# A change to a kernel

A Trainium2 kernel in raw Bass. Each change is traced through the code before it is run; then its result is given, and at the end why.

## The inputs

From the reference program:

~~~python
D_MODEL = 1024
BATCH = 1
SEQ = 1024
DEPTH = 1
DA_HEADS = 4
DA_HALF = 64
DA_VDIM = 2 * DA_HALF
DA_WIDTH = DA_HEADS * DA_VDIM
ROPE_THETA = 500000.0
ROPE_DIM = DA_HALF // 4
QBLK = 128
RET_HEADS = 4
RET_KDIM = 128
RET_VDIM = 128
RET_WIDTH = RET_HEADS * RET_VDIM
RET_THETA = 10000.0
RCHUNK = 128
SPLIT_SIZES = [DA_WIDTH, DA_WIDTH, DA_WIDTH,
               RET_HEADS * RET_KDIM, RET_HEADS * RET_KDIM, RET_WIDTH, RET_WIDTH,
               D_MODEL, D_MODEL]
IN_COLS = sum(SPLIT_SIZES)
N_GROUPS = 4
EXPERTS_PER_GROUP = 8
N_EXPERTS = N_GROUPS * EXPERTS_PER_GROUP
TOP_K = 2
EXPERT_FF = 512
MOE_BLOCK = 128
EPS = 1e-6
kernel_name = "hybrid_diffattn_retention_hiermoe"
_drawn_inputs = setup_inputs
def setup_inputs(seed: int = 0) -> dict:
    key = jax.random.key(seed)
    ks = jax.random.split(key, 24)
    nrm = lambda k, shape, fan: jax.random.normal(k, shape, jnp.float32) * fan ** -0.5
    gain = lambda k, shape: 1.0 + 0.02 * jax.random.normal(k, shape, jnp.float32)
    L = DEPTH
    x = jax.random.normal(ks[0], (BATCH, SEQ, D_MODEL), jnp.float32)
    offsets = jax.random.randint(ks[1], (BATCH, 1), 0, 1024, jnp.int32)
    positions = (offsets + jnp.arange(SEQ, dtype=jnp.int32)[None, :]).astype(jnp.int32)
    return {
        "x": x,
        "positions": positions,
        "norm1_g": gain(ks[2], (L, D_MODEL)),
        "w_in": nrm(ks[3], (L, D_MODEL, IN_COLS), D_MODEL),
        "q_norm_g": gain(ks[4], (L, DA_HALF)),
        "k_norm_g": gain(ks[5], (L, DA_HALF)),
        "lambda_q1": 0.1 * jax.random.normal(ks[6], (L, DA_HALF), jnp.float32),
        "lambda_k1": 0.1 * jax.random.normal(ks[7], (L, DA_HALF), jnp.float32),
        "lambda_q2": 0.1 * jax.random.normal(ks[8], (L, DA_HALF), jnp.float32),
        "lambda_k2": 0.1 * jax.random.normal(ks[9], (L, DA_HALF), jnp.float32),
        "diff_subln_g": gain(ks[10], (L, DA_VDIM)),
        "ret_gn_g": gain(ks[11], (L, RET_WIDTH)),
        "ret_gn_b": 0.02 * jax.random.normal(ks[12], (L, RET_WIDTH), jnp.float32),
        "w_branch_a": nrm(ks[13], (L, DA_WIDTH, D_MODEL), DA_WIDTH),
        "w_branch_b": nrm(ks[14], (L, RET_WIDTH, D_MODEL), RET_WIDTH),
        "w_out": nrm(ks[15], (L, D_MODEL, D_MODEL), D_MODEL),
        "norm2_g": gain(ks[16], (L, D_MODEL)),
        "w_group_router": nrm(ks[17], (L, D_MODEL, N_GROUPS), D_MODEL),
        "b_group_router": 0.01 * jax.random.normal(ks[18], (L, N_GROUPS), jnp.float32),
        "w_expert_router": nrm(ks[19], (L, D_MODEL, N_EXPERTS), D_MODEL),
        "b_expert_router": 0.01 * jax.random.normal(ks[20], (L, N_EXPERTS), jnp.float32),
        "w_gate": nrm(ks[21], (L, N_EXPERTS, D_MODEL, EXPERT_FF), D_MODEL),
        "w_up": nrm(ks[22], (L, N_EXPERTS, D_MODEL, EXPERT_FF), D_MODEL),
        "w_down": nrm(ks[23], (L, N_EXPERTS, EXPERT_FF, D_MODEL), EXPERT_FF),
    }
def setup_inputs(seed=0):
    import zlib
    import numpy as np
    out = dict(_drawn_inputs(seed))
    spreads = {}
    factors = {'q_norm_g': 3.25,
     'k_norm_g': 2.864,
     'lambda_q1': 2.716,
     'lambda_k2': 7.36,
     'diff_subln_g': 9.941,
     'ret_gn_g': 15.885,
     'ret_gn_b': 15.703,
     'b_group_router': 12.827,
     'b_expert_router': 14.238,
     'norm2_g': 4.525}
    for name, (base, spread) in spreads.items():
        noise = np.random.default_rng([zlib.crc32(name.encode()), seed]).standard_normal(out[name].shape)
        drawn = base * np.exp(spread * noise) if base else spread * noise
        out[name] = __import__('jax').numpy.asarray(drawn.astype(out[name].dtype))
    for name, factor in factors.items():
        out[name] = (out[name] * factor).astype(out[name].dtype)
    return out
~~~

## The kernel

This version passes the check below. Parts that the changes do not touch are left out, as marked.

~~~python
from contextlib import ExitStack
import math
import numpy as np
import concourse.bass as bass
from concourse import mybir
ALU = mybir.AluOpType
ACT = mybir.ActivationFunctionType
AX_X = mybir.AxisListType.X
F32 = mybir.dt.float32
F32R = mybir.dt.float32r
I32 = mybir.dt.int32
BF16 = mybir.dt.bfloat16
DS = bass.ds
P = 128
EPS = 1e-6
BIG_NEG = -1.0e30
QA, KA, VA, QB, KB, VB, GB, GATE_A, GATE_B = 0, 512, 1024, 1536, 2048, 2560, 3072, 3584, 4608
N_TILES = 8
N_KD = 8
N_HEADS = 4
N_EXP = 32
LAM_INIT = 0.8 - 0.6 * math.exp(-0.3 * 0)
BLOCK = 128
MAX_BLOCKS = 8
FREE = 1
N_UNITS = 16
DMA = 16
# ... lines 28 to 41 left out
TWO_PI = (6.28125, 0.001934051513671875, 1.2556659146e-6)
# ... lines 43 to 48 left out
CONST_AT = {}
# ... lines 50 to 54 left out
LATE = CONST_AT["strict"][0]
# ... lines 56 to 82 left out
def decoder_layer(nc, T):
    with ExitStack() as ctx:
# ... lines 85 to 91 left out
        def sb(name, shape, dt=F32, at=None):
            size = int(np.prod(shape[1:])) * mybir.dt.size(dt)
            return nc.alloc_sbuf_tensor_at(name, shape, dt, offset=place(size) if at is None else at)
# ... lines 95 to 98 left out
        KIB = 1024
        consts = sb("consts", [P, LATE])
        consts_late = []
        def const(name, a=0, b=None):
            lo, hi = CONST_AT[name]
            if lo >= LATE:
                return consts_late[0][:, lo - LATE + a:(hi if b is None else lo + b) - LATE]
            return consts[:, lo + a:(hi if b is None else lo + b)]
        ident = const("ident")
        small = sb("small", [P, 64])
        subln_col = small[:, 8:9]
        subln_scaled = small[:, 9:10]
        lam = small[:, 10:11]
        lam_e = small[:, 12:14]
        lam_s = small[:, 14:16]
# ... lines 114 to 122 stand in the diff
        hTL = [sb(f"hTL{th}", [P, N_KD, 512], F32R, at=R_HT + th * 32 * KIB + 16 * KIB) for th in range(2)]
        wA_in = sb("wA_in", [P, N_KD, 384], F32, at=R_A)
        wAL = sb("wAL", [P, N_KD, 384], F32R, at=R_A)
        wAH = sb("wAH", [P, N_KD, 384], F32R, at=R_A + 12 * KIB)
        wB_in = sb("wB_in", [P, N_KD, 512], F32, at=R_B)
        wBL = sb("wBL", [P, N_KD, 512], F32R, at=R_B)
        wBH = sb("wBH", [P, N_KD, 512], F32R, at=R_B + 16 * KIB)
# ... lines 130 to 135 stand in the diff
        turns = sb("turns", [P, N_TILES, 72], F32, at=R_B + 12 * KIB)
        sin_t = sb("sin_t", [P, N_TILES, 72])
        cos_t = sb("cos_t", [P, N_TILES, 72])
        gain_cos = sb("gain_cos", [P, N_TILES, 2, 64])
# ... lines 140 to 157 left out
        stats = sb("stats", [P, 32])
# ... lines 159 to 171 left out
        g1_row = sb("g1_row", [P, 1024], F32, at=qkS_at + 4 * KIB)
# ... lines 173 to 176 left out
        onR = sb("onR", [P, 128])
        gatedR = sb("gatedR", [P, 128])
        bstat = sb("bstat", [P, 16])
# ... lines 180 to 235 left out
        before = sb("before", [P, 9, 32], F32R, at=late_at)
# ... lines 237 to 291 left out
        PROJ = [psum("proj0", [P, 512]), psum("proj1", [P, 512])]
        SC = psum("scores", [P, 2, 1024])
        TB = psum("turned", [P, 512])
        OB = psum("outs", [P, 512])
        x2_dram = nc.dram_tensor("x2_rows", (1024, 1024), F32, kind="Internal").ap()
        out_rows = T["out"][0]
        w_in_v = T["w_in"][0].rearrange("(k p) c -> p k c", p=P)
# ... lines 299 to 301 left out
        x_v = T["x"][0].rearrange("(i p) d -> p i d", p=P)
# ... lines 303 to 306 left out
        wd_v = T["w_down"][0].rearrange("e (p k) n -> e p (k n)", p=P)
        def bank(n):
            if n < 4:
                return SC[:, n // 2, (n % 2) * 512:(n % 2) * 512 + 512]
# ... lines 311 to 317 stand in the diff
            vA_done ssA_done msA_done rstdA_done gainA_done normA_done ropedA qkTA qkHA scored
            negged exped sums_used probs_done aT1 aT2 pv_done o_sq o_ms o_rstd oN_done
            oTA qkS_done vg_done tanh_done cosB sinB ropedB sg_done qkTB kv_done U_done
            st_done sT_done oB bn_step bn_r onR_done gate_step gated gTB wC_landed0
            wC_landed1 wC_high wC_low oT_high oT_low gates_done ys_done sig_tanh sig_mul merged_step
            wD_landed0 wD_landed1 wD_high wD_low mH mL d_done x2_done router_in wrg_done n2_sq n2_rstd x2T_done x2T_out lg_done logit_done masks_out
# ... lines 324 to 336 stand in the diff
            if s < 2 * N_TILES:
                return "AB"[s // N_TILES], s % N_TILES, s % N_TILES
            return "A", s - 2 * N_TILES, s - N_TILES
# ... lines 340 to 363 left out
        STARTS_FREE = """t_free ssA_done ropedB sg_done qkTA gated gTB U_done sT_done
# ... lines 365 to 386 stand in the diff
                for j, col in enumerate((QB, KB, VB, GB)):
                    sp.dma_start(wB_in[:, :, 128 * j:128 * j + 128],
                                 w_in_v[:, :, DS(h * 128 + col, 128)]).then_inc(S["wB_landed"], DMA)
# ... lines 390 to 406 left out
            def load_router():
# ... lines 408 to 411 left out
                sp.dma_start(g2_cols[:], T["norm2_g"][0].rearrange("(k p) -> p k", p=P),
                             allow_slow_non_contiguous=True).then_inc(S["router_in"], DMA)
# ... lines 414 to 490 left out
        def _(pe):
            pe.wait_ge(S["consts_in"], DMA)
            def turn_tile(i):
                pe.wait_ge(S["xn_done"], i + 1)
                if i >= 2:
                    pe.wait_ge(S["hL_done"], 2 * i)
                for half in range(2):
                    for k in range(4 * half, 4 * half + 4):
# ... lines 499 to 506 stand in the diff
                    if k == 0:
# ... lines 508 to 514 left out
            def head_steps(h, steps, more=True):
# ... lines 516 to 522 left out
                def project(s, ks):
                    unit, i, n = tiles_of(s, more)[0]
                    if unit is None:
                        first_gates((len(ks) + 1) // 2)
                        return
                    if ks[0] == 0:
                        last_unit, _, last_n = tile_at(s - 2)
                        if last_unit == "A":
                            pe.wait_ge(S["gainA_done"], h24 + (3 * last_n + 3))
                        elif last_unit == "B":
                            pe.wait_ge(S["tanh_done"], h8 + (last_n + 1) + FREE)
                    if ks[0] == 0 and h == 0 and unit == "A":
                        pe.wait_ge(S["hL_done"], 2 * i + 2)
                    wh, wl, cols = (wAH, wAL, 384) if unit == "A" else (wBH, wBL, 512)
                    for k in ks:
                        if i == 0:
                            pe.wait_ge(S[f"w{unit}_low"], h8 + (n + k + 1))
                        last = split3(pe, PROJ[s % 2][:, 0:cols],
                                      (hTH[i // 4][:, k, i % 4 * 128:(i % 4 + 1) * 128], hTL[i // 4][:, k, i % 4 * 128:(i % 4 + 1) * 128]),
                                      (wh[:, k, :], wl[:, k, :]), k == 0, k == 7)
                    if ks[-1] == 7:
                        last.then_inc(S["proj" + unit], 1)
                if steps[0] == 0:
                    project(0, range(6))
                for s in steps:
                    (u0, _, _), (u1, i1, n1), (u2, i2, n2), (u3, i3, n3) = tiles_of(s, more)
                    if u1 == "A":
# ... lines 550 to 552 left out
                        pe.transpose(TB[:, 128:256], qkA[:, 128:256], ident).then_inc(S["qkTA"], 1)
                    if u1 == "B":
                        pe.wait_ge(S["ropedB"], h8 * 2 + (2 * n1 + 2) + FREE)
                        take_turned()
# ... lines 557 to 562 stand in the diff
                        if i1 == 0:
# ... lines 564 to 580 left out
                    if u1 == "B":
# ... lines 582 to 584 left out
# ... lines 585 to 590 stand in the diff
                            pe.wait_ge(S["oN_done"], h8 + 8)
                        else:
                            pe.wait_ge(S["onR_done"], h8 + n2 + FREE)
                            pe.wait_ge(S["U_done"], h7 + n2 + FREE)
                        last = pe.matmul(OB[:, 0:128], sT[:, i2 % 2, :], vg[:, i2 % 2, 0:128], start=True, stop=(i2 == 0))
                        if i2 > 0:
                            last = pe.matmul(OB[:, 0:128], qkT[:, i2 % 2, 0:128], U[:, i2 % 2, :], start=False, stop=True)
                        last.then_inc(S["oB"], 1)
                    if u1 == "B" and i1 < N_TILES - 1:
                        pe.wait_ge(S["U_done"], h7 + n1 + FREE)
# ... lines 601 to 607 stand in the diff
                        for j in range(min(4, i2 + 1)):
                            last = pe.transpose(TB[:, j * 128:(j + 1) * 128], probs[:, 0, j * 128:(j + 1) * 128], ident)
# ... lines 610 to 809 left out
            for e in range(N_EXP):
# ... lines 811 to 820 left out
# ... lines 821 to 827 stand in the diff
                pe.wait_ge(S["xeL_done"], n + (N_EXP + 1))
                pe.wait_ge(S["v_lo"], n * 6 + 6)
# ... lines 830 to 832 left out
                turn_rows(pe, hid, TB, 4, 4).then_inc(S["hidT_done"], 1)
# ... lines 834 to 840 stand in the diff
            def high(dst, src_, landed, value, done, n=1):
                act.wait_ge(landed, value)
                act.activation(dst, src_, ACT.Copy).then_inc(done, n)
# ... lines 844 to 850 left out
            def head_steps(h, steps, more=True):
                h8, h48, h64 = times(act, h, 8), times(act, h, 48), times(act, h, 64)
                for s in steps:
# ... lines 854 to 864 left out
                    if u3 == "A":
                        act.wait_ge(S["pv_done"], h8 + (n3 + 1) + FREE)
                        act.activation(oN[:], OB[:, 0:128], ACT.Square, scale=P ** -0.5, accum_out=ms_o).then_inc(S["o_sq"], 1)
                    if u0 == "A":
                        act.wait_ge(S["projA"], h8 + (n0 + 1))
# ... lines 870 to 875 stand in the diff
                        par = i0 % 2
                        act.wait_ge(S["projB"], h8 + (n0 + 1) + FREE)
                        if i0 == 0:
                            act.wait_ge(S["head_consts"], h + 1)
# ... lines 880 to 885 left out
                        act.activation(qkS[:, 0:2, :], src_bank[:, 0:128].rearrange("p (a b) -> p a b", a=2), ACT.Copy,
                                       scale=head_c[:, 0:1]).then_inc(S["qkS_done"], 1)
                        act.activation(qkS[:, 2:4, :], src_bank[:, 128:256].rearrange("p (a b) -> p a b", a=2), ACT.Copy,
                                       scale=head_c[:, 1:2]).then_inc(S["qkS_done"], 1)
                        act.activation(vg[:, par, :], src_bank[:, 256:512], ACT.Copy).then_inc(S["vg_done"], 1)
                        act.activation(sg[:, i0 % 4, :], src_bank[:, 384:512], ACT.Tanh, scale=0.5).then_inc(S["tanh_done"], 1)
                    if u0 == "B" and not more:
                        if s % 8 in PREP_C:
                            high_C(4 * DMA, 0, PREP_C[s % 8])
                    if not more and s in PREP_T:
# ... lines 896 to 903 stand in the diff
                        else:
                            high(wAH[:, ks[0]:ks[-1] + 1, :], wA_in[:, ks[0]:ks[-1] + 1, :],
                                 S["wA_landed"], h48 + 6 * DMA, S["wA_high"], len(ks))
                    if u2 == "A":
# ... lines 908 to 925 left out
                    if u1 == "A":
                        L = (i1 + 1) * 128
                        act.wait_ge(S["negged"], h8 + (n1 + 1))
# ... lines 929 to 941 stand in the diff
            def high_tile(i):
                for half in range(2):
# ... lines 944 to 964 stand in the diff
            act.wait_ge(S["gated"], 8 * N_HEADS + FREE)
# ... lines 966 to 1048 left out
            for half, turned, done in ((0, "x0_T", "x0_H"), (1, "xeT_done", "xeH_done")):
                ks = slice(4 * half, 4 * half + 4)
# ... lines 1051 to 1070 left out
            def block_steps(n, e, b):
# ... lines 1072 to 1079 left out
                act.activation(y[:], SC[:, 1, :], ACT.Copy, scale=cur_w[:, 0:1]).then_inc(S["y_out"], 1)
            act.wait_ge(S["scattered"], DMA * N_EXP)
            overflow(act, block_steps)
# ... lines 1083 to 1088 stand in the diff
                    pool.wait_ge(S["x_ms_done"], i + 1)
# ... lines 1090 to 1097 stand in the diff
            pool.tensor_scalar(rope_sin[:, 0:2, 0, :], gains[:, :, 8:16], -1.0, None, ALU.mult).then_inc(S["tables_made"], 1)
            pool.wait_ge(S["tables_made"], 4)
            for a in range(2):
# ... lines 1101 to 1104 left out
                pool.tensor_copy(gain_cos[:, :, a, 16:64], gains[:, a, 16:64].unsqueeze(1).to_broadcast([P, N_TILES, 48])
                                 ).then_inc(S["tables_made"], 1)
                for u in range(2):
# ... lines 1108 to 1114 stand in the diff
                    (u0, i0, n0), (u1, i1, n1), (u2, i2, n2), (u3, i3, n3) = tiles_of(s, more)
                    if s == 3:
                        pool.wait_ge(S["qkS_done"], h8 * 2 + FREE)
                        pool.wait_ge(S["sT_done"], h8 + FREE)
                        lo = CONST_AT["ret_q"][0]
                        pool.tensor_copy(head_c[:], consts[:, lo:lo + 16].rearrange("p (a b) -> p b a", b=4)[:, DS(h, 1), :]
                                         .rearrange("p a b -> p (a b)")).then_inc(S["head_consts"], 1)
                    if u3 == "A":
                        pool.wait_ge(S["o_sq"], h8 + (n3 + 1))
                        pool.wait_ge(S["sums_used"], h * 24 + (3 * n3 + 3))
                        pool.tensor_tensor(rstd_o, ms_o, eps_o[:, i3 % 2:i3 % 2 + 1], ALU.add).then_inc(S["o_ms"], 1)
                        pool.wait_ge(S["o_ms"], h8 + (n3 + 1))
                        pool.tensor_tensor(rstd_o, rstd_o, mhalf[:, 0:1], ALU.pow).then_inc(S["o_rstd"], 1)
                    if u3 == "B":
                        if i3 == 0:
                            pool.wait_ge(S["gn_landed"], h * 32 + 32)
                        pool.wait_ge(S["onR_done"], h8 + (n3 + 1) + FREE)
                        pool.tensor_tensor(onR[:], onR[:], gn_rows[:, 0, :], ALU.mult).then_inc(S["gate_step"], 1)
                        pool.wait_ge(S["gate_step"], h8 * 2 + (2 * n3 + 1))
                        pool.tensor_tensor(onR[:], onR[:], gn_rows[:, 1, :], ALU.add).then_inc(S["gate_step"], 1)
                        pool.wait_ge(S["gate_step"], h8 * 2 + (2 * n3 + 2))
                        pool.wait_ge(S["gTB"], h8 + n3 + FREE)
                        pool.wait_ge(S["sg_done"], h8 + (n3 + 1) + FREE)
                        pool.tensor_tensor(gatedR[:], onR[:], sg[:, i3 % 4, :], ALU.mult).then_inc(S["gated"], 1)
                    if u0 == "A":
                        pool.wait_ge(S["ssA_done"], h8 + (n0 + 1) + FREE)
                        pool.tensor_scalar(ms_qk, ms_qk, EPS, None, ALU.add).then_inc(S["msA_done"], 1)
# ... lines 1142 to 1148 stand in the diff
                        pool.wait_ge(S["ropedB"], h8 * 2 + 2 * n0 + FREE)
                        pool.tensor_tensor(qkSin[:, 0:4:2, :], qkS[:, 1:4:2, :], sin, ALU.mult).then_inc(S["sinB"], 1)
                        pool.tensor_tensor(qkSin[:, 1:4:2, :], qkS[:, 0:4:2, :], sin, ALU.mult).then_inc(S["sinB"], 1)
                    if u2 == "B":
                        pool.wait_ge(S["bn_step"], h * 24 + (3 * n2 + 3))
                        pool.tensor_tensor(bstat[:, 9:10], bstat[:, 8:9], mhalf[:, 0:1], ALU.pow).then_inc(S["bn_r"], 1)
# ... lines 1155 to 1178 left out
            def gather_again(j):
                pool.wait_ge(S["xeT_done"], j + 1)
                pool.wait_ge(S["scattered"], DMA * (j - N_GROUPS + 1))
# ... lines 1182 to 1188 stand in the diff
            gather_rows(1)
            pool.wait_ge(S["first_sum"], 2)
            pool.tensor_scalar(first_ms[:], first_ms[:], EPS, None, ALU.add).then_inc(S["first_norm"], 1)
            pool.wait_ge(S["first_norm"], 1)
            pool.tensor_tensor(first_r[:], first_ms[:], mhalf[:, 0:1], ALU.pow).then_inc(S["first_norm"], 1)
            pool.wait_ge(S["rows_weighed"], 3)
            gather_rows(2)
            pool.wait_ge(S["hidT_done"], 1)
# ... lines 1197 to 1204 stand in the diff
                if N_GROUPS <= r + 1 < N_EXP:
                    gather_again(r + 1)
            def block_moves(n, e, b):
# ... lines 1208 to 1214 stand in the diff
                pool.tensor_copy(cur_r[:], r_rows[:, DS(col, 1)]).then_inc(S["idx_copied"], 1)
# ... lines 1216 to 1237 left out
        def _(dve):
# ... lines 1239 to 1246 left out
            def low_turned(c, th):
                tok = slice(th * 512, th * 512 + 512)
                dve.wait_ge(S["oT_high"], 4 * th + c + 1)
                dve.tensor_tensor(oTL[:, 2 * c:2 * c + 2, tok], oT[:, 2 * c:2 * c + 2, tok], oTH[:, 2 * c:2 * c + 2, :].bitcast(F32),
                                  ALU.subtract).then_inc(S["oT_low"], 1)
# ... lines 1252 to 1258 stand in the diff
                    else:
                        low(wAL[:, kk, :], wA_in[:, kk, :], wAH[:, kk, :], S["wA_high"], h8 + (8 + kk.stop), S["wA_low"], len(ks))
                for s in steps:
                    (u0, i0, n0), (u1, i1, n1), (u2, i2, n2), (u3, i3, n3) = tiles_of(s, more)
                    src_bank = PROJ[s % 2]
                    if u1 == "A":
                        dve.wait_ge(S["qkHA"], h8 + (n1 + 1))
                        dve.tensor_tensor(qkTL[:, 0:i1 + 2:i1 + 1, :], TB[:, 0:256].rearrange("p (a b) -> p a b", a=2),
                                          qkTH[:, 0:i1 + 2:i1 + 1, :].bitcast(F32), ALU.subtract
# ... lines 1268 to 1273 stand in the diff
                        dve.scalar_tensor_tensor(probs[:, 0, 0:L], probs[:, 1, 0:L], map2_scale, probs[:, 0, 0:L],
                                                 ALU.mult, ALU.subtract).then_inc(S["probs_done"], 1)
# ... lines 1276 to 1300 left out
                    if u1 == "B" and i1 < N_TILES - 1:
# ... lines 1302 to 1304 left out
                        else:
# ... lines 1306 to 1316 stand in the diff
                        if n0 == 0 and steps[0] == 0:
# ... lines 1318 to 1332 left out
                        dve.wait_ge(S["ropedA"], h8 + (n0 + 1))
# ... lines 1334 to 1343 stand in the diff
                        if i0:
# ... lines 1345 to 1350 stand in the diff
                    if u0 == "B" and not more:
                        if s % 8 in PREP_C:
                            low_C(PREP_C[s % 8] + 1, 0, PREP_C[s % 8])
                    if not more and s in PREP_T:
# ... lines 1355 to 1362 stand in the diff
                        dve.scalar_tensor_tensor(eps_o[:, i1 % 2:i1 % 2 + 1], rowsum[:, 0:1], EPS, rowsum[:, 0:1], ALU.mult, ALU.mult
                                                 ).then_inc(S["sums_used"], 1)
# ... lines 1365 to 1371 stand in the diff
                dve.tensor_scalar(x_ms[:, i:i + 1], x_ss[:, i:i + 1], 1.0 / 1024, EPS, ALU.mult, ALU.add
# ... lines 1373 to 1379 stand in the diff
            def low_tile(i):
                for half in range(2):
                    dve.wait_ge(S["hH_done"], 2 * i + half + 1)
                    cols = slice(i % 4 * 128, (i % 4 + 1) * 128)
                    dve.tensor_tensor(hTL[i // 4][:, 4 * half:4 * half + 4, cols], x_bank(i, half).rearrange("p (k c) -> p k c", k=4),
                                      hTH[i // 4][:, 4 * half:4 * half + 4, cols].bitcast(F32), ALU.subtract).then_inc(S["hL_done"], 1)
            count = [0]
            def angle(ins):
# ... lines 1388 to 1423 stand in the diff
            dve.wait_ge(S["gated"], 8 * N_HEADS + FREE)
            def low_merged(i):
                dve.wait_ge(S["mH"], i + 1)
                tok, part = slice(i * 128, i * 128 + 128), slice(i % 4 * 128, i % 4 * 128 + 128)
# ... lines 1428 to 1605 left out
            for half, ready, done in ((0, "x0_H", "x0_L"), (1, "xeH_done", "xeL_done")):
                dve.wait_ge(S[ready], 1)
                ks = slice(4 * half, 4 * half + 4)
# ... lines 1609 to 1611 left out
            def rows_out(e):
# ... lines 1613 to 1617 left out
                dve.scalar_tensor_tensor(y[:], SC[:, 1, :], w_rows[:, expert_at(e):expert_at(e) + 1], xe[e % 4][:], ALU.mult, ALU.add
                                         ).then_inc(S["y_out"], 1)
# ... lines 1620 to 1630 stand in the diff
# ... lines 1631 to 1636 left out
                    dve.tensor_copy(r_rows[:, 0:32], bank(3)[:, 32:64]).then_inc(S["rows_weighed"], 1)
                    dve.tensor_copy(w_rows[:, 0:32], bank(3)[:, 0:32]).then_inc(S["rows_weighed"], 1)
# ... lines 1639 to 1657 left out
                    dve.tensor_tensor(w_low[c][:], w_in6[c][:], w_high[c][:].bitcast(F32), ALU.subtract).then_inc(S["v_lo"], 1)
# ... lines 1659 to 1680 left out
~~~

## The check

Each version is built for the chip and then run in the instruction-level simulator with its race detector on. The run must end, and the outputs must be finite and agree with the reference within bounds. A version can fail by a data race, a semaphore race, a deadlock, NaN or inf, wrong values, a read of memory that it has not written, or a refusal by the build. The simulator fills memory that was never written with NaN and refuses most reads of bytes that still belong to an earlier tile.

## Change 1, to the kernel above

~~~diff
--- before.py
+++ after.py
@@ -114,9 +114,7 @@
         x_ss = small[:, 16:24]
         x_rstd = small[:, 24:32]
         x_ms = small[:, 32:40]
-        posf = small[:, 40:48]
         g2x = small[:, 48:56]
-        posi = sb("posi", [P, 8], I32)
         R_HT, R_A, R_B, R_OT = place(64 * KIB), place(24 * KIB), place(32 * KIB), place(32 * KIB)
         R_WORK = cursor[0]
         hTH = [sb(f"hTH{th}", [P, N_KD, 512], F32R, at=R_HT + th * 32 * KIB) for th in range(2)]
@@ -130,6 +128,10 @@
         x_all = sb("x_all", [P, N_TILES, 1024], F32, at=R_OT)
         oT = sb("oT", [P, 8, 1024], F32, at=R_OT)
         oTL = sb("oTL", [P, 8, 1024], F32R, at=R_OT)
+        pos_rows = sb("pos_rows", [N_TILES, P], I32, at=R_B + 2 * KIB)
+        pos_rows_f = sb("pos_rows_f", [N_TILES, P], F32, at=R_B + 3 * KIB)
+        g1_one = sb("g1_one", [1, 1024], F32, at=R_B + 20 * KIB)
+        ones_row = sb("ones_row", [1, P], F32, at=R_B + 24 * KIB)
         lam_rows = sb("lam_rows", [P, 4, 64], F32, at=R_B + 4 * KIB)
         lam_prod = sb("lam_prod", [P, 2, 64], F32, at=R_B + 6 * KIB)
         ang = sb("ang", [P, N_TILES, 72], F32, at=R_B + 8 * KIB)
@@ -311,7 +313,7 @@
             return [PROJ[0], PROJ[1], TB, OB][n - 4][:, :]
         def x_bank(i, half):
             return bank(2 * half + (1 if i else 0))
-        names = """pos_in late_in g1_in consts_in gains_in small_in x_in0 x_in1 x_in2 x_in3 x_sq_done x_ms_done x_rstd_done
+        names = """pos_in first_turned x_next wA_first late_in g1_in consts_in gains_in small_in x_in0 x_in1 x_in2 x_in3 x_sq_done x_ms_done x_rstd_done
             xn_done xT_done hH_done hL_done lam_step ang_step trig_done
             tables_made
             wA_landed wA_high wA_low wB_landed wB_high wB_low gn_landed t_free projA projB sqA_done
@@ -324,13 +326,14 @@
             route_step place_step before_done pos_mm rows_mm
             weight_exps x0_T x0_H x0_L tables_done w_land0 w_land1 w_land2 w_land3 w_land4 w_land5 w_land6 w_land7 w_land8 w_land9 w_used
             w_split w_lows idx_copied xe_landed0 xe_landed1 xe_landed2 xe_landed3 xeT_done xeH_done xeL_done silu_done hid_done hidT_done
-            hidH_done hidL_done y_out y_half scattered x2_stored out_stored again_landed0 again_landed1 xs_done first_sum first_norm cur_landed rows_weighed head_consts xe_zero v_w v_hi v_lo""".split()
+            hidH_done hidL_done y_out scattered x2_stored out_stored again_landed0 again_landed1 xs_done first_sum first_norm cur_landed rows_weighed head_consts xe_zero v_w v_hi v_lo""".split()
         S = {n: sem(n) for n in names}
         block = ctx.enter_context(nc.Block())
         FILL, ROUND = range(0, 3), range(3, 19)
         PREP_C = {3: 0, 5: 1, 6: 2}
         PREP_T = {12: 0, 15: 1, 16: 2, 17: 3}
-        PREP = {3: [0, 1], 4: [2], 5: [3, 4], 6: [5], 7: [6, 7]}
+        PREP = {3: [0, 1], 4: [2], 5: [3, 4], 6: [5], 7: [6, 7],
+                11: [0, 1], 12: [2, 3], 13: [4, 5], 14: [6], 15: [7]}
         def tile_at(s):
             if s < 0:
                 return None, 0, 0
@@ -365,22 +368,27 @@
             exped tanh_done onR_done pv_done projB qkS_done y_out""".split()
         @block.sync
         def _(sp):
+            sp.dma_start(consts[:], T["consts"][:, 0:LATE]).then_inc(S["consts_in"], DMA)
+            sp.dma_start(x_all[:, 0, :], x_v[:, 0, :]).then_inc(S["x_in0"], DMA)
+            sp.dma_start(g1_one[:], T["norm1_g"][0:1]).then_inc(S["g1_in"], DMA)
+            for half, done in enumerate(("wA_first", "wA_landed")):
+                for j, col in enumerate((QA, KA, VA)):
+                    sp.dma_start(wA_in[:, 4 * half:4 * half + 4, 128 * j:128 * j + 128],
+                                 w_in_v[:, 4 * half:4 * half + 4, col:col + 128]).then_inc(S[done], DMA)
+            sp.dma_start(x_all[:, 1, :], x_v[:, 1, :]).then_inc(S["x_next"], DMA)
             for name in STARTS_FREE:
                 sp.sem_inc(S[name], FREE)
-            sp.dma_start(x_all[:, 0:2, :], x_v[:, 0:2, :]).then_inc(S["x_in0"], DMA)
-            sp.dma_start(g1_row[:], T["norm1_g"][0].partition_broadcast(P)).then_inc(S["g1_in"], DMA)
             def load_A(head):
                 for j, col in enumerate((QA, KA, VA)):
                     sp.dma_start(wA_in[:, :, 128 * j:128 * j + 128],
                                  w_in_v[:, :, DS(head * 128 + col, 128)]).then_inc(S["wA_landed"], DMA)
-            load_A(0)
             for j in (1, 2, 3):
                 sp.dma_start(x_all[:, 2 * j:2 * j + 2, :], x_v[:, 2 * j:2 * j + 2, :]).then_inc(S[f"x_in{j}"], DMA)
             sp.dma_start(subln_col, T["diff_subln_g"][0].rearrange("(p o) -> p o", o=1),
                          allow_slow_non_contiguous=True).then_inc(S["small_in"], DMA)
             for j, n in enumerate(("lambda_q1", "lambda_k1", "lambda_q2", "lambda_k2")):
                 sp.dma_start(lam_rows[:, j, :], T[n][0].partition_broadcast(P)).then_inc(S["small_in"], DMA)
-            sp.wait_ge(S["trig_done"], 2)
+            sp.wait_ge(S["trig_done"], 3)
             sp.wait_ge(S["lam_step"], 4)
             def load_B(h, h8):
                 sp.wait_ge(S["projB"], h8 + FREE)
@@ -499,8 +507,13 @@
                         last = pe.transpose(x_bank(i, half)[:, k % 4 * 128:(k % 4 + 1) * 128],
                                             x_all[:, i, k * 128:(k + 1) * 128], ident)
                     last.then_inc(S["xT_done"], 1)
+            pe.wait_ge(S["ang_step"], 1)
+            pe.transpose(TB[:, 0:8], pos_rows_f[:], ident[0:8, 0:8]).then_inc(S["first_turned"], 1)
+            pe.wait_ge(S["g1_in"], DMA + 1)
+            for half, spare in enumerate((PROJ[1], OB)):
+                pe.matmul(spare[:, :], ones_row[:], g1_one[:, half * 512:half * 512 + 512], start=True, stop=True
+                          ).then_inc(S["first_turned"], 1)
             turn_tile(0)
-            turn_tile(1)
             first_pieces = [(g, k) for g in range(2) for k in range(8)]
             def first_gates(n):
                 for g, k in first_pieces[:n]:
@@ -557,6 +570,8 @@
                         pe.transpose(TB[:, 0:128], qkR[:, 0:2, :].rearrange("p a b -> p (a b)"), ident)
                         pe.transpose(TB[:, 128:256], qkR[:, 2:4, :].rearrange("p a b -> p (a b)"), ident).then_inc(S["qkTB"], 1)
                     project(s, [6, 7])
+                    if h == 0 and s == 0:
+                        turn_tile(1)
                     if h == 0 and s == 5:
                         pe.wait_ge(S["hL_done"], 16)
                     if u1 == "A":
@@ -585,6 +600,8 @@
                         turned_free()
                         pe.matmul(bank(0)[:, 0:128], qkT[:, i1 % 2, 128:256], qkT[:, i1 % 2, 0:128],
                                   start=True, stop=True).then_inc(S["st_done"], 1)
+                    if u2 == "B" and i2 == 0:
+                        project(s + 1, [0])
                     if u2 == "B":
                         pe.wait_ge(S["sT_done"], h8 + (n2 + 1) + FREE)
                         if i2 == 0:
@@ -601,7 +618,8 @@
                         pe.wait_ge(S["vg_done"], h8 + (n1 + 1))
                         pe.matmul(bank(2)[:, 0:128], qkR[:, 2:4, :].rearrange("p a b -> p (a b)"), vg[:, i1 % 2, 0:128],
                                   start=True, stop=True).then_inc(S["kv_done"], 1)
-                    project(s + 1, [0])
+                    if u2 != "B" or i2 > 0:
+                        project(s + 1, [0])
                     if u2 == "A":
                         pe.wait_ge(S["probs_done"], h8 + (n2 + 1))
                         take_turned()
@@ -821,7 +839,7 @@
                 turn_rows(pe, hid if e else hid_first, TB, 4, 4).then_inc(S["hidT_done"], 1)
             run_down(N_EXP - 2, (5,))
             last_down()
-            pe.wait_ge(S["y_out"], N_EXP + FREE)
+            pe.wait_ge(S["y_out"], N_EXP + 1 + FREE)
             def block_products(n, e, b):
                 pe.wait_ge(S["xe_landed0"], n * DMA + DMA * (N_EXP // 4 + 1))
                 turn_x(0)
@@ -834,7 +852,7 @@
                 pe.wait_ge(S["hidL_done"], n + (N_EXP + 1))
                 for c in (4, 5):
                     down(pe, c, c).then_inc(S["w_used"], 1)
-                pe.wait_ge(S["y_out"], n + (N_EXP + 1) + FREE)
+                pe.wait_ge(S["y_out"], n + (N_EXP + 2) + FREE)
             overflow(pe, block_products, all_tables)
         @block.scalar
         def _(act):
@@ -870,6 +888,9 @@
                         act.wait_ge(S["normA_done"], h8 + n0)
                         act.activation(qkG[:], src_bank[:, 0:256], ACT.Square, scale=0.125).then_inc(S["sqA_done"], 1)
                         act.activation(V[:, i0, :], src_bank[:, 256:384], ACT.Copy).then_inc(S["vA_done"], 1)
+                    if h == 0 and s == 0:
+                        high_tile(1)
+                        square_tile(2)
                     if h == 0 and s < 5:
                         square_tile(s + 3)
                     if u0 == "B":
@@ -896,8 +917,8 @@
                         high_turned(PREP_T[s], 0)
                     if u0 == "B" and not more:
                         pass
-                    elif s % 8 in PREP:
-                        ks = PREP[s % 8]
+                    elif s in PREP:
+                        ks = PREP[s]
                         if u0 == "A":
                             high(wBH[:, ks[0]:ks[-1] + 1, :], wB_in[:, ks[0]:ks[-1] + 1, :],
                                  S["wB_landed"], h64 + 4 * DMA, S["wB_high"], len(ks))
@@ -929,13 +950,14 @@
                         for c in (1, 0):
                             act.activation(probs[:, c, 0:L], SC[:, c, 0:L], ACT.Exp, bias=negmax[:, c:c + 1],
                                            accum_out=rowsum[:, c:c + 1]).then_inc(S["exped"], 1)
-            act.dma_start(consts[:], T["consts"][:, 0:LATE]).then_inc(S["consts_in"], DMA)
-            act.dma_start(posi[:], T["positions"][0].rearrange("(i p) -> p i", p=P),
-                          allow_slow_non_contiguous=True).then_inc(S["pos_in"], DMA)
+                    if h == 0 and s == 1:
+                        act.wait_ge(S["lam_step"], 2)
+                        act.activation(lam_e, lam_s, ACT.Exp).then_inc(S["lam_step"], 1)
+            act.dma_start(pos_rows[:], T["positions"][0].rearrange("(i p) -> i p", p=P)).then_inc(S["pos_in"], DMA)
             for j, n in enumerate(("q_norm_g", "k_norm_g")):
                 act.dma_start(gains[:, j, :], T[n][0].partition_broadcast(P)).then_inc(S["gains_in"], DMA)
             def square_tile(i):
-                act.wait_ge(S[f"x_in{i // 2}"], DMA)
+                act.wait_ge(S["x_next" if i == 1 else f"x_in{i // 2}"], DMA)
                 if i:
                     act.wait_ge(S["x_sq_done"], i)
                 act.activation(x_sq[:], x_all[:, i, :], ACT.Square, accum_out=x_ss[:, i:i + 1]).then_inc(S["x_sq_done"], 1)
@@ -944,21 +966,22 @@
                     act.wait_ge(S["xT_done"], 2 * i + half + 1)
                     act.activation(hTH[i // 4][:, 4 * half:4 * half + 4, i % 4 * 128:(i % 4 + 1) * 128],
                                    x_bank(i, half).rearrange("p (k c) -> p k c", k=4), ACT.Copy).then_inc(S["hH_done"], 1)
+            act.wait_ge(S["consts_in"], DMA)
+            act.activation(lam_e[:, 0:1], const("half_pi"), ACT.Sin).then_inc(S["trig_done"], 1)
             square_tile(0)
-            square_tile(1)
-            act.wait_ge(S["consts_in"], DMA)
-            act.wait_ge(S["ang_step"], 9)
-            act.activation(sin_t[:], ang[:], ACT.Sin).then_inc(S["trig_done"], 1)
-            act.activation(cos_t[:], turns[:], ACT.Sin, scale=-1.0, bias=const("half_pi")).then_inc(S["trig_done"], 1)
+            for half, spare in enumerate((PROJ[1], OB)):
+                act.wait_ge(S["first_turned"], 2 + half)
+                act.activation(g1_row[:, half * 512:half * 512 + 512], spare[:, :], ACT.Copy).then_inc(S["g1_in"], 1)
             high_tile(0)
             for k in range(8):
-                high(wAH[:, k, :], wA_in[:, k, :], S["wA_landed"], 3 * DMA, S["wA_high"])
-            high_tile(1)
-            square_tile(2)
-            head_steps(0, FILL[:1])
-            act.wait_ge(S["lam_step"], 2)
-            act.activation(lam_e, lam_s, ACT.Exp).then_inc(S["lam_step"], 1)
-            head_steps(0, FILL[1:])
+                if k == 2:
+                    act.wait_ge(S["ang_step"], 9)
+                    act.activation(sin_t[:], ang[:], ACT.Sin).then_inc(S["trig_done"], 1)
+                    act.activation(cos_t[:], turns[:], ACT.Sin, scale=-1.0, bias=const("half_pi")).then_inc(S["trig_done"], 1)
+                high(wAH[:, k, :], wA_in[:, k, :], S["wA_first" if k < 4 else "wA_landed"], 3 * DMA, S["wA_high"])
+            square_tile(1)
+            act.activation(stats[:, 20:21], const("half_pi"), ACT.Exp).then_inc(S["trig_done"], 1)
+            head_steps(0, FILL)
             for h in range(N_HEADS - 1):
                 head_steps(h, ROUND)
             head_steps(N_HEADS - 1, ROUND, more=False)
@@ -1083,6 +1106,7 @@
         @block.gpsimd
         def _(pool):
             mhalf = const("minus_half")
+            pool.memset(ones_row[:], 1.0).then_inc(S["g1_in"], 1)
             pool.wait_ge(S["consts_in"], DMA)
             def x_powers(tiles):
                 for i in tiles:
@@ -1090,8 +1114,8 @@
                     pool.tensor_tensor(x_rstd[:, i:i + 1], x_ms[:, i:i + 1], mhalf[:, 0:1], ALU.pow).then_inc(S["x_rstd_done"], 1)
             pool.tensor_copy(identB[:], ident).then_inc(S["tables_made"], 1)
             pool.tensor_copy(causalB[:], const("causal")).then_inc(S["tables_made"], 1)
-            x_powers(range(2))
-            pool.wait_ge(S["trig_done"], 2)
+            x_powers(range(1))
+            pool.wait_ge(S["trig_done"], 3)
             pool.wait_ge(S["gains_in"], 2 * DMA)
             pool.tensor_scalar(gains[:, 0, :], gains[:, 0, :], 0.125, None, ALU.mult).then_inc(S["tables_made"], 1)
             pool.wait_ge(S["tables_made"], 3)
@@ -1108,7 +1132,7 @@
                     pool.tensor_tensor(gain_sin[:, :, a, 8 * u:8 * u + 8], sin_t[:, :, 0:8],
                                        (gains[:, a, 0:8] if u else rope_sin[:, a, 0, :]).unsqueeze(1).to_broadcast([P, N_TILES, 8]),
                                        ALU.mult).then_inc(S["tables_made"], 1)
-            x_powers([2])
+            x_powers([1])
             def head_steps(h, steps, more=True):
                 h8 = times(pool, h, 8)
                 for s in steps:
@@ -1142,7 +1166,7 @@
                         pool.wait_ge(S["msA_done"], h8 + (n0 + 1))
                         pool.tensor_tensor(rstd_qk, ms_qk, mhalf[:, 0:4], ALU.pow).then_inc(S["rstdA_done"], 1)
                     if h == 0 and s < 5:
-                        x_powers([s + 3])
+                        x_powers([2, 3] if s == 0 else [s + 3])
                     if u0 == "B":
                         sin = sin_t[:, i0, 8:72].unsqueeze(1).to_broadcast([P, 2, 64])
                         pool.wait_ge(S["qkS_done"], h8 * 2 + (2 * n0 + 2) + FREE)
@@ -1182,7 +1206,7 @@
                 pool.indirect_dma_start(out=xe[j % 4][:], out_offset=None, in_=out_rows, in_offset=ids_of(ids2_rows, j),
                                         bounds_check=1023, oob_is_err=False).then_inc(S[f"again_landed{j % 2}"], DMA)
             def scatter_rows(j, rows=y):
-                pool.wait_ge(S["y_out"], j + 1 + FREE)
+                pool.wait_ge(S["y_out"], j + 1 + (j == N_EXP - 1) + FREE)
                 pool.indirect_dma_start(out=out_rows, out_offset=ids_of(ids_rows, j), in_=rows[:], in_offset=None,
                                         bounds_check=1023, oob_is_err=False).then_inc(S["scattered"], DMA)
             gather_rows(0)
@@ -1197,8 +1221,6 @@
             gather_rows(3)
             pool.wait_ge(S["out_stored"], N_TILES * DMA)
             for r in range(1, N_EXP + 1):
-                if r == N_EXP:
-                    pool.wait_ge(S["y_half"], 1)
                 scatter_rows(r - 1, y if r < N_EXP else y_last)
                 if r + 3 < N_EXP:
                     gather_rows(r + 3)
@@ -1208,7 +1230,7 @@
                 pool.sem_clear(S["idx_copied"])
                 pool.sem_clear(S["cur_landed"])
                 col = pool.snap(b * N_EXP + e)
-                results, back = pool.snap(n + (N_EXP + 1) + FREE), pool.snap(n * DMA + DMA * (N_EXP + 1))
+                results, back = pool.snap(n + (N_EXP + 2) + FREE), pool.snap(n * DMA + DMA * (N_EXP + 1))
                 pool.tensor_copy(cur_ids[:], ids_rows[:, DS(col, 1)]).then_inc(S["idx_copied"], 1)
                 pool.tensor_copy(cur_ids2[:], ids2_rows[:, DS(col, 1)]).then_inc(S["idx_copied"], 1)
                 pool.tensor_copy(cur_w[:], w_rows[:, DS(col, 1)]).then_inc(S["idx_copied"], 1)
@@ -1252,7 +1274,7 @@
             def head_steps(h, steps, more=True):
                 h8, h7, h24 = h * 8, h * 7, h * 24
                 def split_weights(s):
-                    ks = PREP[s % 8]
+                    ks = PREP[s]
                     kk = slice(ks[0], ks[-1] + 1)
                     if tile_at(s)[0] == "A":
                         low(wBL[:, kk, :], wB_in[:, kk, :], wBH[:, kk, :], S["wB_high"], h8 + kk.stop, S["wB_low"], len(ks))
@@ -1268,6 +1290,8 @@
                                           ).then_inc(S["t_free"], 1)
                     if h == 0 and 1 <= s <= 5:
                         low_tile(s + 1 if s < 5 else 7)
+                    if h == 0 and s == 1:
+                        lam_sums()
                     if u2 == "A":
                         L = (i2 + 1) * 128
                         dve.wait_ge(S["sums_used"], h24 + (3 * n2 + 3))
@@ -1306,11 +1330,6 @@
                             dve.wait_ge(S["U_done"], h7 + n1 + FREE)
                             dve.scalar_tensor_tensor(U[:, (i1 + 1) % 2, :], U[:, i1 % 2, :], head_c[:, 2:3], bank(2)[:, 0:128],
                                                      ALU.mult, ALU.add).then_inc(S["U_done"], 1)
-                    if u2 == "B":
-                        dve.wait_ge(S["bn_r"], h8 + (n2 + 1))
-                        dve.wait_ge(S["gated"], h8 + n2 + FREE)
-                        dve.tensor_scalar(onR[:], OB[:, 0:128], bstat[:, 6:7], bstat[:, 9:10], ALU.subtract, ALU.mult
-                                          ).then_inc(S["onR_done"], 1)
                     if u0 == "A":
                         dve.wait_ge(S["vA_done"], h8 + (n0 + 1))
                         dve.wait_ge(S["ssA_done"], h8 + (n0 + 1) + FREE)
@@ -1334,10 +1353,16 @@
                         dve.wait_ge(S["qkTA"], h8 + n0 + FREE)
                         dve.tensor_tensor(qkA[:].rearrange("p (g d) -> p g d", g=4), x4,
                                           rstd_qk.unsqueeze(2).to_broadcast([P, 4, 64]), ALU.mult).then_inc(S["normA_done"], 1)
+                    if h == 0 and s == 0:
+                        low_tile(1)
+                        mean_tile(2)
                     if h == 0 and s < 5:
                         mean_tile(s + 3)
+                    if h == 0 and s == 0:
+                        norm_tile(2)
                     if h == 0 and s == 4:
                         low_tile(6)
+                        norm_tile(7)
                     if u0 == "B":
                         dve.wait_ge(S["cosB"], h8 + (n0 + 1))
                         dve.wait_ge(S["sinB"], h8 * 2 + (2 * n0 + 2))
@@ -1345,6 +1370,12 @@
                             dve.wait_ge(S["kv_done"], h7 + n0)
                         dve.tensor_tensor(qkR[:, 0:4:2, :], qkCos[:, 0:4:2, :], qkSin[:, 0:4:2, :], ALU.subtract).then_inc(S["ropedB"], 1)
                         dve.tensor_tensor(qkR[:, 1:4:2, :], qkCos[:, 1:4:2, :], qkSin[:, 1:4:2, :], ALU.add).then_inc(S["ropedB"], 1)
+                    if u2 == "B":
+                        dve.wait_ge(S["bn_r"], h8 + (n2 + 1))
+                        dve.wait_ge(S["gated"], h8 + n2 + FREE)
+                        dve.tensor_scalar(onR[:], OB[:, 0:128], bstat[:, 6:7], bstat[:, 9:10], ALU.subtract, ALU.mult
+                                          ).then_inc(S["onR_done"], 1)
+                    if u0 == "B":
                         dve.wait_ge(S["tanh_done"], h8 + (n0 + 1) + FREE)
                         dve.scalar_tensor_tensor(sg[:, i0 % 4, :], sg[:, i0 % 4, :], 1.0, vg[:, i0 % 2, 128:256], ALU.add, ALU.mult
                                                  ).then_inc(S["sg_done"], 1)
@@ -1355,8 +1386,10 @@
                         low_turned(PREP_T[s], 0)
                     if u0 == "B" and not more:
                         pass
-                    elif s % 8 in PREP and u0 is not None:
+                    elif s in PREP and u0 is not None:
                         split_weights(s)
+                    if h == 0 and s == 1:
+                        lam_finish()
                     if u1 == "A":
                         dve.wait_ge(S["exped"], h8 * 2 + (2 * n1 + 2) + FREE)
                         dve.reciprocal(map2_inv, rowsum[:, 1:2]).then_inc(S["sums_used"], 1)
@@ -1365,7 +1398,7 @@
                         dve.wait_ge(S["sums_used"], h24 + (3 * n1 + 1))
                         dve.scalar_tensor_tensor(map2_scale, rowsum[:, 0:1], lam, map2_inv, ALU.mult, ALU.mult
                                                  ).then_inc(S["sums_used"], 1)
-                    if h == 0 and s < 5:
+                    if h == 0 and s < 4:
                         norm_tile(s + 3)
             def mean_tile(i):
                 dve.wait_ge(S["x_sq_done"], i + 1)
@@ -1373,7 +1406,7 @@
                                   ).then_inc(S["x_ms_done"], 1)
             def norm_tile(i):
                 if i == 0:
-                    dve.wait_ge(S["g1_in"], DMA)
+                    dve.wait_ge(S["g1_in"], DMA + 3)
                 dve.wait_ge(S["x_rstd_done"], i + 1)
                 dve.scalar_tensor_tensor(x_all[:, i, :], x_all[:, i, :], x_rstd[:, i:i + 1], g1_row[:], ALU.mult, ALU.mult
                                          ).then_inc(S["xn_done"], 1)
@@ -1388,36 +1421,37 @@
                 count[0] += 1
                 ins.then_inc(S["ang_step"], 1)
                 dve.wait_ge(S["ang_step"], count[0])
+            def lam_sums():
+                dve.wait_ge(S["small_in"], 5 * DMA)
+                dve.tensor_tensor(lam_prod[:], lam_rows[:, 0:4:2, :], lam_rows[:, 1:4:2, :], ALU.mult).then_inc(S["lam_step"], 1)
+                dve.wait_ge(S["lam_step"], 1)
+                dve.tensor_reduce(lam_s, lam_prod[:], AX_X, ALU.add).then_inc(S["lam_step"], 1)
+            def lam_finish():
+                dve.wait_ge(S["lam_step"], 3)
+                dve.scalar_tensor_tensor(lam, lam_e[:, 0:1], LAM_INIT, lam_e[:, 1:2], ALU.add, ALU.subtract).then_inc(S["lam_step"], 1)
+                dve.tensor_scalar(subln_scaled, subln_col, 0.5 * (LAM_INIT - 1.0), None, ALU.mult).then_inc(S["lam_step"], 1)
             dve.wait_ge(S["pos_in"], DMA)
+            angle(dve.tensor_copy(pos_rows_f[:], pos_rows[:]))
             dve.wait_ge(S["consts_in"], DMA)
-            angle(dve.tensor_copy(posf, posi[:]))
-            angle(dve.tensor_tensor(ang[:], posf.unsqueeze(2).to_broadcast([P, 8, 72]),
+            dve.wait_ge(S["first_turned"], 1)
+            angle(dve.tensor_tensor(ang[:], TB[:, 0:8].unsqueeze(2).to_broadcast([P, 8, 72]),
                                     const("freq").unsqueeze(1).to_broadcast([P, 8, 72]), ALU.mult))
             angle(dve.tensor_scalar(turns[:], ang[:], 1.0 / (2 * math.pi), MAGIC, ALU.mult, ALU.add))
             angle(dve.tensor_scalar(turns[:], turns[:], -MAGIC, None, ALU.add))
-            for part in TWO_PI:
+            for n, part in enumerate(TWO_PI):
                 angle(dve.scalar_tensor_tensor(ang[:], turns[:], -part, ang[:], ALU.mult, ALU.add))
+                if n == 0:
+                    mean_tile(0)
+                if n == 1:
+                    norm_tile(0)
             angle(dve.tensor_scalar(ang[:], ang[:], PI_BELOW, -PI_BELOW, ALU.min, ALU.max))
             angle(dve.scalar_tensor_tensor(turns[:], ang[:], -1.0, ang[:], ALU.mult, ALU.max))
-            for i in range(2):
-                mean_tile(i)
-            for i in range(2):
-                norm_tile(i)
             low_tile(0)
             for k in range(8):
                 low(wAL[:, k, :], wA_in[:, k, :], wAH[:, k, :], S["wA_high"], k + 1, S["wA_low"])
-            low_tile(1)
-            mean_tile(2)
-            norm_tile(2)
-            head_steps(0, FILL[:1])
-            dve.wait_ge(S["small_in"], 5 * DMA)
-            dve.tensor_tensor(lam_prod[:], lam_rows[:, 0:4:2, :], lam_rows[:, 1:4:2, :], ALU.mult).then_inc(S["lam_step"], 1)
-            dve.wait_ge(S["lam_step"], 1)
-            dve.tensor_reduce(lam_s, lam_prod[:], AX_X, ALU.add).then_inc(S["lam_step"], 1)
-            dve.wait_ge(S["lam_step"], 3)
-            dve.scalar_tensor_tensor(lam, lam_e[:, 0:1], LAM_INIT, lam_e[:, 1:2], ALU.add, ALU.subtract).then_inc(S["lam_step"], 1)
-            dve.tensor_scalar(subln_scaled, subln_col, 0.5 * (LAM_INIT - 1.0), None, ALU.mult).then_inc(S["lam_step"], 1)
-            head_steps(0, FILL[1:])
+            mean_tile(1)
+            norm_tile(1)
+            head_steps(0, FILL)
             for h in range(N_HEADS - 1):
                 head_steps(h, ROUND)
             head_steps(N_HEADS - 1, ROUND, more=False)
@@ -1620,11 +1654,11 @@
             def last_rows():
                 e = N_EXP - 1
                 dve.wait_ge(S[f"again_landed{e % 2}"], DMA * ((e - N_GROUPS) // 2 + 1))
-                for half, done in ((0, "y_half"), (1, "y_out")):
+                for half in range(2):
                     cols = slice(half * 512, half * 512 + 512)
                     dve.wait_ge(S["w_used"], 6 * N_EXP - 1 + half)
                     dve.scalar_tensor_tensor(y_last[:, cols], SC[:, 0, cols], w_rows[:, expert_at(e):expert_at(e) + 1], xe[e % 4][:, cols],
-                                             ALU.mult, ALU.add).then_inc(S[done], 1)
+                                             ALU.mult, ALU.add).then_inc(S["y_out"], 1)
             for c in (0, 1):
                 low_piece(use_of(1, c))
             for e in range(N_EXP - 1):
~~~

### Trace

1. Hunks in order.
 - `posf`, `posi` go. `pos_rows`, `pos_rows_f`, `g1_one` and `ones_row` appear inside R_B at +2, +3, +20 and +24 KiB.
 - Semaphores `first_turned`, `x_next`, `wA_first` are added and `y_half` goes. PREP gains keys 11 to 15.
 - SP issues consts, x tile 0, g1, the wA halves and x tile 1 first, and waits `trig_done` 3.
 - PE transposes positions into TB and multiplies ones by g1 into PROJ[1] and OB. `turn_tile(1)` moves into step 0, and `project(s + 1, [0])` moves for the first B tile.
 - `y_out` bounds rise by one.
 - ACT gets dummy Sin and Exp, g1_row copies, `high_tile(1)` in step 0 and the lambda Exp in step 1.
 - Pool gets a memset, changed `x_powers` and a new scatter bound.
 - DVE gets reordered tiles, `lam_sums`/`lam_finish`, a later `onR` and a new angle chain.

2. R_B bytes. `pos_rows` takes 2 to 2.5 KiB, `pos_rows_f` 3 to 3.5, `lam_rows` 4 to 5, `lam_prod` 6 to 6.5, `ang` 8 to 10.25, `turns` 12 to 14.25, `g1_one` 20 to 24, `ones_row` 24 to 24.5. None overlap. Can the B load (0 to 16 KiB) overtake a reader? SP waits `trig_done` 3 and `lam_step` 4. The third `trig_done` is the cos, which follows `ang_step` 9 and thus every position read; `lam_step` 4 follows the product and the reduce. `wBH` (16 to 32 KiB) is written by ACT, which earlier waited `first_turned` 3, after both PE reads of `g1_one` and `ones_row`. Closed.

3. Position chain. DVE waits `pos_in` 16 and copies int32 to fp32 (`ang_step` 1). PE waits 1 and transposes [8,128] to TB[:, 0:8] with an 8 by 8 identity. DVE waits `first_turned` 1, which only PE raises, and reads TB as its one PSUM input. Count: copy 1, product 2, turns 3 and 4, three parts 5 to 7, clamp 8, abs 9. ACT waits 9. TB is next written by PE for q/k transposes, after rope work that DVE does later. This agrees.

4. g1 semaphore. `g1_in` receives 16 from the DMA, 1 from `pool.memset(ones_row...)` and 2 from ACT. PE waits 17: ACT's two need `first_turned` 2 and 3, which come after PE's wait, so 17 can only be the whole DMA plus the memset. DVE waits 19, everything. Could 15 DMA steps plus others reach 17? Only the memset is available, giving 16. The Trainium skill's DMA page advises a dedicated semaphore, zero at first DMA use, with waits in multiples of 16; here the memset may land before the DMA is finished. The count itself is unambiguous, since no subset reaches the bound; a stricter rule of the checker about mixing is left as a residue.

5. g1 matmuls: K=1, 128 rows out, 512 fp32 columns, one full bank each. ACT copies them to `g1_row`. PROJ[1] is next written by `project(1, [0])`, which waits `hL_done` 4. OB is first reused by the later PV product. `hL_done` depends on ACT's `high_tile`, issued after the copies on a FIFO engine. Ordered.

6. Start-up cycle? ACT: consts, Sin, square 0, copies, `high_tile(0)`, highs 0 and 1, `ang_step` 9. DVE: steps to 5, `mean_tile(0)` (needs x_sq 1), step 6, `norm_tile(0)` (needs `g1_in` 19 and `x_rstd_done` 1). Pool does `x_powers(range(1))` before waiting `trig_done` 3. PE turns tile 0 after `xn_done` 1, and ACT follows. DVE reaches 9 without anything from ACT after the copies. No cycle.

7. Tile 1. ACT squares it after the wA highs, having waited `x_next`. Pool finishes its tables after `trig_done` 3 and runs `x_powers([1])`; DVE's `mean_tile(1)` and `norm_tile(1)` stand before head steps. PE in step 0 runs `project(0, [6, 7])`, then `turn_tile(1)` into banks 1 and 3, untouched so far. ACT `high_tile(1)`, DVE `low_tile(1)`, then `project(1, [0])` passes at `hL_done` 4. The printed head of the PE step has no earlier tile turn. Later turn calls are in left-out lines.

8. Tiles 2 to 7. Step 0 DVE: mean 2, mean 3, norm 2, norm 3 at the end. Pool step 0: `[2, 3]`, waiting `x_ms_done` 3 and 4, both before norm 2. Steps 1 to 3 give norms 4 to 6; step 4 gives mean 7, low 6, norm 7. Pool's power 7 comes after `rstdA_done`, whose inputs DVE made earlier in step 4. Each tile occurs once, in order.

9. wA halves. For k=0..3 `wA_first` 48, for k=4..7 `wA_landed` 48. Head 1 waits `h48 + 6 * DMA` with h=0, 96, and 48 came from the second half. The totals agree. PREP keys 11 to 15 cover k=0..7 once, and ACT and DVE use the same table.

10. Lambda. DVE step 1: `lam_sums` raises 1 and 2; ACT's Exp after its scores raises 3; `lam_finish` raises 4 and 5. ACT's Exp needs `negged`, which is assumed from earlier score work, and DVE's `lam_finish` precedes only the `exped` wait. Does `map2_scale` read `lam` too early on the same engine? Between stand the reciprocal, the eps operation and a wait on `sums_used` 1, raised by the reciprocal after `lam`. The Trainium skill says one intervening Vector operation or a semaphore removes the stale read; both are present. The dummy Sin in `lam_e` column 0 is followed by a chain through `trig_done` 3, Pool, DVE and `lam_step` 2 before Exp rewrites it. `stats[:, 20:21]` has its owner, if any, in left-out lines; it is written before any head step.

11. B phase. At s=10, i2=0, `project(11, [0])` waits `tanh_done` for tile 9 (n=1), produced by ACT in s=9; the other steps keep the old place, so it is issued exactly once. DVE `onR` now follows the rope. Pool gives `sinB` before `bn_r`, and needs `ropedB` only of the previous tile; `gated` for n3 needs the previous `onR_done`. At s=16 with u0 = A, DVE finishes its A work before `onR`, and Pool's A work also precedes `bn_r`. No loop.

12. Last rows. 31 experts raise `y_out` 31 times, `last_rows` twice: 33 + FREE. The scatter of j=31 waits 31+1+1+FREE = 33 + FREE; j=30 waits 31 + FREE. PE waits 33 + FREE, and the overflow block n waits n+34+FREE. The replacement for `y_half` is complete in the printed lines.

13. Nothing followed leads to a failure. The riskiest new access is PE's read of `ones_row` and `g1_one`, closed by `pe.wait_ge(S["g1_in"], DMA + 1)`. The residue is the mixed use of `g1_in`, the semaphore total and left-out lines. The forecast is a pass.

Verdict before the run: it passes the check (chance of passing: 75 in 100).

### Result

The version passed the check. It also gave the right result on a Trainium2 chip.

## Why change 1 passed

A near version read memory that it had not written, or went out of bounds:

~~~text
RuntimeError: Attempt to read data for sbuf tensor small_50 (id: 7) accessed memory that's uninitialized
~~~

From that version to this one:

~~~diff
--- before.py
+++ after.py
@@ -1389,4 +1389,6 @@
                     elif s in PREP and u0 is not None:
                         split_weights(s)
+                    if h == 0 and s == 1:
+                        lam_finish()
                     if u1 == "A":
                         dve.wait_ge(S["exped"], h8 * 2 + (2 * n1 + 2) + FREE)
@@ -1399,6 +1401,4 @@
                     if h == 0 and s < 4:
                         norm_tile(s + 3)
-                    if h == 0 and s == 1:
-                        lam_finish()
             def mean_tile(i):
                 dve.wait_ge(S["x_sq_done"], i + 1)
~~~

The change splits DVE's old lambda block into `lam_sums()` and `lam_finish()` and moves both, with ACT's `Exp`, inside head step 1. In that same step the `u1 == "A"` block takes `lam` as an operand of `dve.scalar_tensor_tensor(map2_scale, rowsum[:, 0:1], lam, ...)`.

`lam` is `small[:, 10:11]`, and among the printed lines only `lam_finish` writes it. Before the change the block stood between `FILL[:1]` and `FILL[1:]`, so `lam` was finished before step 1 began. Now only the position of `lam_finish()` inside step 1 puts the write before the read. `lam_finish()` stands before `if u1 == "A":`, on the same DVE queue. Between write and read come the reciprocal, the `eps_o` operation and the wait on `sums_used`. The Trainium skill says one intervening Vector operation, or a semaphore, removes the stale same-engine read.

The near version differs only in where `lam_finish()` stands: after the `u1 == "A"` block and `norm_tile`. Its first `map2_scale` then reads `lam` before any write. The message names tensor `small_50` and uninitialized memory; column 10 is the likely place, since the message gives no column. The deciding rule, no read of unwritten bytes, comes from the check and the message. The near version on a chip: not run.

The trace in hindsight. Step 10 decided it: it asked whether `map2_scale` reads `lam` too early and closed this with the order of lines. Its words "precedes only the `exped` wait" are false: in step 1 `lam_finish` also stands ahead of the `sums_used` wait and of `norm_tile(4)` with its `x_rstd_done` wait for 5. Step 13 gave the `g1_in` read as the riskiest; the near run points to `lam` instead.

The result settles for this version the doubt of step 4 about mixing DMA and compute increments on `g1_in`, and that of step 10 about `stats[:, 20:21]`. Step 10 assumed that `negged` comes from earlier score work, and steps 7 and 13 rested on left-out lines.

To carry over. When a setup block moves from between steps into a step, check that on its engine the final write stands before that step's first read of the value, and that between them lies a wait on an increment of that write or of a later compute operation of that engine (here `sums_used` 1, raised by the reciprocal), or an explicit drain.
